# MLP weight staging with alternating homes for the fourth block, the first step of the residual scale moved to ScalarE, and an earlier high split in attention

A Trainium2 kernel in raw Bass, reviewed for correctness before it was run.

## The reference

~~~python
import math
import jax, jax.numpy as jnp
from jax import lax
import numpy as np
D_MODEL = 2048
BATCH = 1
SEQ = 512
DEPTH = 1
DEC_BATCH = 8
DEC_SEQ = 4
PAST_LEN = 4096
PAGE_SIZE = 128
N_MEM = 256
POOL_WIDTH = D_MODEL // 2
CONV_WIDTH = D_MODEL - POOL_WIDTH
POOL_WINDOWS = (2, 4, 8, 16)
N_POOL_GROUPS = len(POOL_WINDOWS)
POOL_GC = POOL_WIDTH // N_POOL_GROUPS
POOL_BUF = max(POOL_WINDOWS) - 1
CONV_K = 3
CONV_BUF = CONV_K - 1
N_CONV_HEADS = 8
IN_COLS = POOL_WIDTH + 3 * CONV_WIDTH
N_XHEADS = 4
XHEAD_DIM = D_MODEL // N_XHEADS
D_FF = 4 * D_MODEL
EPS = 1e-6
kernel_name = "hymba_pool_conv_memxattn_step"
def _rms(x, g):
    xf = x.astype(jnp.float32)
    y = xf * lax.rsqrt(jnp.mean(xf * xf, axis=-1, keepdims=True) + EPS)
    return (y * g.astype(jnp.float32)).astype(x.dtype)
def _pool_mixer(u_prev, u, pos0, w_pool, pool_scale):
    Bn, L, _ = u.shape
    ext = jnp.concatenate([u_prev, u], axis=1).astype(jnp.float32)
    cs = jnp.concatenate([jnp.zeros((Bn, 1, POOL_WIDTH), jnp.float32),
                          jnp.cumsum(ext, axis=1)], axis=1)
    end = cs[:, POOL_BUF + 1:POOL_BUF + 1 + L]
    pos = pos0 + jnp.arange(L)
    outs = []
    for g, w in enumerate(POOL_WINDOWS):
        sl = slice(g * POOL_GC, (g + 1) * POOL_GC)
        start = cs[:, POOL_BUF + 1 - w:POOL_BUF + 1 - w + L, sl]
        count = jnp.minimum(w, pos + 1).astype(jnp.float32)[None, :, None]
        mean = (end[..., sl] - start) / count
        d = (mean - u[..., sl].astype(jnp.float32)).astype(u.dtype)
        outs.append(jnp.einsum('blc,cd->bld', d, w_pool[g]))
    y = jnp.concatenate(outs, axis=-1) * pool_scale
    new_prev = jnp.concatenate([u_prev, u], axis=1)[:, -POOL_BUF:]
    return y, new_prev
def _conv_mixer(conv_prev, bg, cg, v, conv_w):
    L = v.shape[1]
    z = cg * v
    ext = jnp.concatenate([conv_prev, z], axis=1)
    c = conv_w[0] * ext[:, 0:L] + conv_w[1] * ext[:, 1:L + 1] + conv_w[2] * ext[:, 2:L + 2]
    return bg * c, ext[:, -CONV_BUF:]
def _mem_kv(mem, g_mem, w_k, w_v):
    m = _rms(mem, g_mem)
    Bn = mem.shape[0]
    k = (m @ w_k).reshape(Bn, N_MEM, N_XHEADS, XHEAD_DIM)
    v = (m @ w_v).reshape(Bn, N_MEM, N_XHEADS, XHEAD_DIM)
    return k, v
def _cross_attn(h, k, v, w_q, w_o):
    Bn, L, _ = h.shape
    q = (h @ w_q).reshape(Bn, L, N_XHEADS, XHEAD_DIM)
    s = jnp.einsum('blhd,bmhd->bhlm', q, k).astype(jnp.float32) / math.sqrt(XHEAD_DIM)
    p = jax.nn.softmax(s, axis=-1).astype(h.dtype)
    o = jnp.einsum('bhlm,bmhd->blhd', p, v).reshape(Bn, L, D_MODEL)
    return o @ w_o
def _layer(x, mem_k, mem_v, pool_prev, conv_prev, pos0,
           norm_mix, w_in, w_pool, pool_scale, conv_w, w_out,
           norm_attn, w_q, w_o, norm_mlp, w_up, w_down):
    h = _rms(x, norm_mix)
    proj = h @ w_in
    u = proj[..., :POOL_WIDTH]
    bg = proj[..., POOL_WIDTH:POOL_WIDTH + CONV_WIDTH]
    cg = proj[..., POOL_WIDTH + CONV_WIDTH:POOL_WIDTH + 2 * CONV_WIDTH]
    v = proj[..., POOL_WIDTH + 2 * CONV_WIDTH:]
    ya, new_pool = _pool_mixer(pool_prev, u, pos0, w_pool, pool_scale)
    yb, new_conv = _conv_mixer(conv_prev, bg, cg, v, conv_w)
    x = x + jnp.concatenate([ya, yb], axis=-1) @ w_out
    x = x + _cross_attn(_rms(x, norm_attn), mem_k, mem_v, w_q, w_o)
    hm = _rms(x, norm_mlp) @ w_up
    x = x + jnp.square(jax.nn.relu(hm)) @ w_down
    return x, new_pool, new_conv
def setup_inputs(seed: int = 0) -> dict:
    key = jax.random.key(seed)
    ks = jax.random.split(key, 24)
    f = jnp.float32
    n = lambda k, shape, s: jax.random.normal(k, shape, f) * s
    return {
        "x_prompt": n(ks[0], (BATCH, SEQ, D_MODEL), 1.0),
        "x_sample": n(ks[1], (DEC_BATCH, DEC_SEQ, D_MODEL), 1.0),
        "mem_prompt": n(ks[2], (BATCH, N_MEM, D_MODEL), 1.0),
        "cache_mem_k": n(ks[3], (DEPTH, DEC_BATCH, N_MEM, N_XHEADS, XHEAD_DIM), 1.0),
        "cache_mem_v": n(ks[4], (DEPTH, DEC_BATCH, N_MEM, N_XHEADS, XHEAD_DIM), 1.0),
        "state_pool": n(ks[5], (DEPTH, DEC_BATCH, POOL_BUF, POOL_WIDTH), 1.0),
        "state_conv": n(ks[6], (DEPTH, DEC_BATCH, CONV_BUF, CONV_WIDTH), 1.0),
        "norm_mix": 1.0 + n(ks[7], (DEPTH, D_MODEL), 0.05),
        "w_in": n(ks[8], (DEPTH, D_MODEL, IN_COLS), D_MODEL ** -0.5),
        "w_pool": n(ks[9], (DEPTH, N_POOL_GROUPS, POOL_GC, POOL_GC), POOL_GC ** -0.5),
        "pool_scale": 1.0 + n(ks[10], (DEPTH, POOL_WIDTH), 0.05),
        "conv_w": n(ks[11], (DEPTH, CONV_K, CONV_WIDTH), CONV_K ** -0.5),
        "w_out": n(ks[12], (DEPTH, D_MODEL, D_MODEL), D_MODEL ** -0.5),
        "norm_attn": 1.0 + n(ks[13], (DEPTH, D_MODEL), 0.05),
        "norm_mem": 1.0 + n(ks[14], (DEPTH, D_MODEL), 0.05),
        "w_q": n(ks[15], (DEPTH, D_MODEL, D_MODEL), D_MODEL ** -0.5),
        "w_k": n(ks[16], (DEPTH, D_MODEL, D_MODEL), D_MODEL ** -0.5),
        "w_v": n(ks[17], (DEPTH, D_MODEL, D_MODEL), D_MODEL ** -0.5),
        "w_o": n(ks[18], (DEPTH, D_MODEL, D_MODEL), D_MODEL ** -0.5),
        "norm_mlp": 1.0 + n(ks[19], (DEPTH, D_MODEL), 0.05),
        "w_up": n(ks[20], (DEPTH, D_MODEL, D_FF), D_MODEL ** -0.5),
        "w_down": n(ks[21], (DEPTH, D_FF, D_MODEL), D_FF ** -0.5),
        "norm_final": 1.0 + n(ks[22], (D_MODEL,), 0.05),
    }
def reference(x_prompt, x_sample, mem_prompt, cache_mem_k, cache_mem_v, state_pool, state_conv,
              norm_mix, w_in, w_pool, pool_scale, conv_w, w_out,
              norm_attn, norm_mem, w_q, w_k, w_v, w_o,
              norm_mlp, w_up, w_down, norm_final):
    xp, xs = x_prompt, x_sample
    pool_p, conv_p, memk_p, memv_p, pool_s, conv_s = [], [], [], [], [], []
    for l in range(DEPTH):
        lw = (norm_mix[l], w_in[l], w_pool[l], pool_scale[l], conv_w[l], w_out[l],
              norm_attn[l], w_q[l], w_o[l], norm_mlp[l], w_up[l], w_down[l])
        mk, mv = _mem_kv(mem_prompt, norm_mem[l], w_k[l], w_v[l])
        zp = jnp.zeros((xp.shape[0], POOL_BUF, POOL_WIDTH), xp.dtype)
        zc = jnp.zeros((xp.shape[0], CONV_BUF, CONV_WIDTH), xp.dtype)
        xp, npool, nconv = _layer(xp, mk, mv, zp, zc, 0, *lw)
        pool_p.append(npool); conv_p.append(nconv); memk_p.append(mk); memv_p.append(mv)
        xs, spool, sconv = _layer(xs, cache_mem_k[l], cache_mem_v[l], state_pool[l], state_conv[l],
                                  PAST_LEN, *lw)
        pool_s.append(spool); conv_s.append(sconv)
    y_prompt = _rms(xp, norm_final)
    y_sample = _rms(xs, norm_final)
    return (y_prompt, y_sample,
            jnp.stack(pool_p), jnp.stack(conv_p), jnp.stack(memk_p), jnp.stack(memv_p),
            jnp.stack(pool_s), jnp.stack(conv_s))
_drawn_inputs = setup_inputs
def setup_inputs(seed=0):
    import zlib
    import numpy as np
    out = dict(_drawn_inputs(seed))
    spreads = {}
    factors = {'norm_attn': 8.0}
    for name, (base, spread) in spreads.items():
        noise = np.random.default_rng([zlib.crc32(name.encode()), seed]).standard_normal(out[name].shape)
        drawn = base * np.exp(spread * noise) if base else spread * noise
        out[name] = __import__('jax').numpy.asarray(drawn.astype(out[name].dtype))
    for name, factor in factors.items():
        out[name] = (out[name] * factor).astype(out[name].dtype)
    return out
~~~

## The kernel before

This version passed the check below.

Parts that the change does not touch are left out, as marked.

~~~python
import concourse.bass as bass
from concourse import mybir
from contextlib import ExitStack, contextmanager
F32 = mybir.dt.float32
F32R = mybir.dt.float32r
ACT = mybir.ActivationFunctionType
ALU = mybir.AluOpType
AX = mybir.AxisListType
ds = bass.ds
P = 128
D = 2048
KT = D // P
SEQ, NB, DEC = 512, 8, 4
SAMPLE = NB * DEC
TOK = SEQ + SAMPLE
HALF = TOK // 2
CH = 8
MEM = 256
HEADS, HT = 4, 4
HD = HT * P
FF_CHUNKS = 8
WINDOWS = (16, 8, 4, 2)
PAD = 16
POOL_LINE = PAD + SEQ + NB * (PAD + DEC)
POOL_KEEP = 15
CPAD = 2
CONV_LINE = CPAD + SEQ + NB * (CPAD + DEC)
EPS = 1e-6
SCALE = float(HD) ** -0.5
RING = 4
UNIT = 1024
MEM_PIECES = ((0, 2), (2, 4), (4, 8), (8, 12), (12, 16))
G_MIX, G_ATTN, G_MEM, G_MLP, G_FINAL = (KT * n for n in range(5))
POOL_SCALE = 5 * KT
CONV_W = POOL_SCALE + CH
ONES = CONV_W + 3 * CH
IDENT = ONES + P
INV = IDENT + P
OWN = INV + PAD
PARAMS = OWN + 2 * SAMPLE
PHASES = [
# ... lines 42 to 60 left out
COUNTS = ("units", "tiles", "rounded", "values", "b", "a", "squares")
# ... lines 62 to 68 left out
START, TOTAL = starts()
UNITS = TOTAL["units"]
GROUPS = 4
SETS = 4
TURNS = 12
MLP = START["up_0"]["units"]
QUADS = 32
PRODUCTS = 7
SLOT_OF = (2, 3, 0, 1, 2, 3, 0)
FREED_BY = (3, 3, 3, 7, 4, 4, 4)
SOURCE_OF = (0, 1, 0, 4, 2, 1, 3)
SUM_OF = {2: 3, 3: 1, 4: 2, 5: 4}
STAGED_AT = (0, 1, 4, 5, 3, 2, 6)
HK = CH // 2
LAST = ((0, 0), (1, 0), (1, 1), (0, 1))
LAST_ORDER = (0, 1, 2, 4, 6, 3, 5)
ORDER = [p // 2 + CH * (p % 2) for p in range(KT)]
RELU_AT = (7, 4, 5, 6)
# ... lines 87 to 92 left out
class Steps:
# ... lines 94 to 103 left out
    @contextmanager
    def loop(self, first, last, each):
        before = self.base + self.n
        with self.eng.Fori(first, last) as i:
# ... lines 108 to 111 left out
def build(nc, weights, x_t, mem_t, params, cache_k, cache_v, pool_state, conv_state,
          y_t, k_t, v_out, pool_new, conv_new):
    ctx = ExitStack()
    with ctx:
# ... lines 116 to 123 left out
        A = at("inner_a", [P, KT, 2, TOK], F32R, a_at)
        B = at("inner_b", [P, CH, 2, TOK], F32R, b_at)
        MEMS = at("mem_split", [P, KT, 2, MEM], F32R, b_at)
        Q = at("queries", [P, KT, TOK], F32, b_at)
        a_half = a_at + CH * 2 * TOK * 4
        MEM_RAW = at("mem_raw", [P, KT, MEM], F32, a_half)
        x_at = room(KT * TOK * 4)
        X = at("residual", [P, KT, TOK], F32, x_at)
        RAW = at("unit_raw", [P, RING, UNIT], F32, room(RING * UNIT * 4))
        WHI = at("unit_high", [P, RING, UNIT], F32R, room(RING * UNIT * 4))
        WLO = at("unit_low", [P, RING, UNIT], F32R, room(RING * UNIT * 4))
        PAR = at("par", [P, PARAMS], F32, room(PARAMS * 4))
        RSTD_AT = room(TOK * 4)
        RSTD = at("rstd", [P, TOK], F32, RSTD_AT)
        SUMS = at("square_sums", [P, TOK], F32, room(TOK * 4))
        RSTDM = at("rstd_mem", [P, MEM + 2], F32, room((MEM + 2) * 4))
        t_at = room(5 * POOL_LINE * 4)
        TA, TB, TC, TD, TE = (at(f"temp_{n}", [P, POOL_LINE], F32, t_at + n * POOL_LINE * 4) for n in range(5))
        PSTATE = at("pool_state_in", [P, 2, NB * PAD], F32, room(2 * NB * PAD * 4))
        PNEW = at("pool_new_out", [P, 2, (NB + 1) * POOL_KEEP], F32, room(2 * (NB + 1) * POOL_KEEP * 4))
        CSTATE = at("conv_state_in", [P, CH, NB * CPAD], F32, room(CH * NB * CPAD * 4))
        cnew_at = room(CH * (NB + 1) * CPAD * 4)
        CNEW = at("conv_new_out", [P, CH, (NB + 1) * CPAD], F32, cnew_at)
        ROWMAX, NEGMAX, ROWSUM, ROWINV = (
            at(name, [P, 12], F32, room(48)) for name in ("row_max", "row_negmax", "row_sum", "row_inv"))
        assert place[0] <= nc.sbuf_usable_end, place[0]
        KV = at("kv_heads", [P, 2, UNIT], F32, a_half)
        CACHE_A = at("cache_ring_a", [P, 2, GROUPS, 512], F32, a_half + 8192)
        PTH = at("probs_turned_high", [P, 2, SEQ], F32R, a_half + 24576)
        PS = at("sample_probs_turned", [P, 2, 2, P], F32, a_half + 28672)
        OS = at("sample_out", [P, 2, HD], F32, a_half + 30720)
# ... lines 155 to 163 left out
        SUMW = at("unit_sum", [P, UNIT], F32, misc_at)
        UP_P1, UP_P6 = X[:, 0, 0:HALF], X[:, 1, 0:HALF]
        PARTIAL = at("partial", [P, 2, HALF], F32, x_at + 8 * TOK * 4)
        SCALE2 = X[:, 2:4, 0:HALF]
        XS = [X[:, 0:2, HALF:TOK], X[:, 2:4, HALF:TOK]]
        HM = at("hidden", [P, CH, HALF], F32, x_at + 4 * TOK * 4)
        SUM0 = at("unit_sum_first", [P, UNIT], F32, t_at + 2 * POOL_LINE * 4)
        STAGE = at("hidden_staged", [P, PRODUCTS, 2, HALF], F32R, x_at + 19584)
        STAGE_END = at("hidden_staged_last", [P, PRODUCTS, 2, HALF], F32R, slots_at[PRODUCTS - 1])
        SQ = at("squares_two", [P, 2, 2, TOK], F32, a_at)
        SQSUM = at("squares_sum", [P, 2, TOK], F32, a_at + 8704)
        RSTDF = at("rstd_final", [P, TOK], F32, a_at + 13056)
        FA, FB, FC = (at(f"final_{n}", [P, TOK], F32, a_at + 15232 + n * TOK * 4) for n in range(3))
        SCALE_E = at("scale_eps", [P, 2, HALF], F32, a_at + 30464)
        SQL = at("squares_last", [P, 4, 2, HALF], F32, a_at + 21760)
        x_kept = nc.dram_tensor("residual_kept", (KT, P, TOK), F32, kind="Internal").ap()
        scale_kept = nc.dram_tensor("scale_kept", (P, 2, HALF), F32, kind="Internal").ap()
        hidden7 = nc.dram_tensor("hidden_kept", (FF_CHUNKS, PRODUCTS, P, HK, 2, HALF), F32, kind="Internal").ap()
        CACHE_T = at("cache_ring_t", [P, 2, GROUPS, 512], F32, t_at)
        CACHE_LOW = at("cache_low_a", [P, SETS, GROUPS, 512], F32, a_at)
        CACHE_B = at("cache_low_b", [P, 2, GROUPS, 512], F32, b_at)
        PROBS = at("probs", [P, 12, MEM], F32, t_at)
        KEYS = at("keys_even", [P, UNIT], F32, t_at + 12288)
        PTL = at("probs_turned_low", [P, 2, SEQ], F32R, t_at + 12288)
        assert cnew_at - t_at >= 16384 and CH * 2 * TOK * 4 >= 34816
        M = ctx.enter_context(nc.psum_tensor("psum_main", [P, 4, 512], F32))
        S = ctx.enter_context(nc.psum_tensor("psum_side", [P, 4, 512], F32))
        def sem(name):
            return ctx.enter_context(nc.semaphore(name))
# ... lines 193 to 261 left out
        negmax_ready = sem("negmax_ready")
        exps = sem("exps")
        probs_ready = sem("probs_ready")
        turned = sem("turned")
        turned_out = sem("turned_out")
        turned_high = sem("turned_high")
        values_high = sem("values_high")
        values_split = sem("values_split")
        os_copied = sem("os_copied")
        pv_done = sem("pv_done")
        dve_steps = sem("dve_steps")
        block = ctx.enter_context(nc.Block())
        def stage(n):
            return STAGE if n < QUADS - 1 else STAGE_END
        def halves(ap):
            return ap.rearrange("p (a b) -> p a b", a=2)
        def pool_map_out(c):
            return (M, S)[c // 2 % 2][:, 2 * (c % 2):2 * (c % 2) + 2, 0:HALF]
        def turned_at(item):
            return item % 2
        def key_place(n):
            return (CACHE_T if n < 2 * SETS else CACHE_A)[:, n % 2]
        def value_place(g, m):
            if g == 0:
                return CACHE_LOW[:, m] if m < SETS else (CACHE_A if m < SETS + 2 else CACHE_B)[:, m % 2]
# ... lines 287 to 295 left out
        def _(sp):
            def load(turn, s):
                sp.dma_start(RAW[:, s, :], weights[turn * RING + s]).then_inc(raw_loaded[s], 16)
            mem_v = mem_t.rearrange("(k p) m -> p k m", p=P)
            load(0, 0)
# ... lines 301 to 310 left out
            for u in range(first // RING * RING, MLP):
                sp.wait_ge(split_ready, u + 1 - RING)
                source = u if u < first else first + ORDER[u - first]
                sp.dma_start(RAW[:, u % RING, :], weights[source]).then_inc(raw_loaded[u % RING], 16)
            def blocks(q):
                if q < QUADS:
# ... lines 317 to 323 left out
                return tuple(w[:, :, n:n + 512] for w in (first, second) for n in (0, 512))
            def into(q, tile):
                return tile if q < QUADS else tile.rearrange("p (u n) -> p u n", u=2)
            for q in range(2 * QUADS):
                w11, w12, w21, w22 = blocks(q)
                if q == 0:
                    sp.wait_ge(split_ready, MLP - 3)
                    sp.dma_start(into(q, RAW[:, 2, :]), w21).then_inc(mlp_raw[2], 16)
                    sp.wait_ge(psum_free, START["o_proj_1"]["tiles"] + 1)
                    sp.dma_start(into(q, SUM0[:, :]), w22).then_inc(mlp_raw[4], 16)
                    sp.wait_ge(split_ready, MLP - 1)
                    sp.dma_start(into(q, RAW[:, 0, :]), w11).then_inc(mlp_raw[0], 16)
                    sp.wait_ge(split_ready, MLP)
                    sp.dma_start(into(q, RAW[:, 1, :]), w12).then_inc(mlp_raw[1], 16)
                    sp.dma_start(into(q, RAW[:, 3, :]), w22).then_inc(mlp_raw[3], 16)
                else:
                    if q == 1:
                        sp.wait_ge(mlp_ready, 5)
                        sp.dma_start(into(q, RAW[:, 2, :]), w21).then_inc(mlp_raw[2], 16)
                    else:
                        sp.wait_ge(mlp_ready, PRODUCTS * (q - 1) + 4)
                        sp.dma_start(into(q, SUMW[:, :]), w22).then_inc(mlp_raw[4], 16)
                    if q > 1:
                        sp.wait_ge(mlp_ready, PRODUCTS * (q - 1) + 5)
                        sp.dma_start(into(q, RAW[:, 2, :]), w21).then_inc(mlp_raw[2], 16)
                    sp.wait_ge(mlp_sum, 4 * q)
                    sp.dma_start(into(q, RAW[:, 0, :]), w11).then_inc(mlp_raw[0], 16)
                    sp.wait_ge(mlp_ready, PRODUCTS * (q - 1) + 6)
                    sp.dma_start(into(q, RAW[:, 1, :]), w12).then_inc(mlp_raw[1], 16)
                    if q == 1:
                        sp.wait_ge(scale_ready, 1)
                        sp.wait_ge(sums_done, 4)
                        sp.dma_start(into(q, SUMW[:, :]), w22).then_inc(mlp_raw[4], 16)
                    sp.wait_ge(mlp_ready, PRODUCTS * q)
                    sp.dma_start(into(q, RAW[:, 3, :]), w22).then_inc(mlp_raw[3], 16)
            y_v = y_t.rearrange("h p t n -> p h t n")
            for h, pieces in ((0, ((0, 4, 1), (4, 8, 2), (8, 12, 3), (12, KT, 4))),
                              (1, ((0, 4, 5), (4, 8, 6), (8, 12, 7), (12, 14, 8), (14, KT, 9)))):
                for t0, t1, count_ready in pieces:
                    sp.wait_ge(y_ready, count_ready)
                    sp.dma_start(y_v[:, h, t0:t1, :], X[:, t0:t1, h * HALF:h * HALF + HALF]).then_inc(y_stored, 16)
            sp.wait_ge(y_stored, 16 * 9)
        @block.gpsimd
        def _(pool):
            x_v = x_t.rearrange("(k p) n -> p k n", p=P)
            pool.wait_ge(mem_loaded[len(MEM_PIECES) - 1], 16)
            def load_x(n):
# ... lines 371 to 474 left out
            for q in range(QUADS - 2):
# ... lines 476 to 480 left out
                if q == KT + 4:
                    pool.wait_ge(scale_ready, 4)
                    pool.dma_start(scale_kept, XS[0]).then_inc(scale_stored, 16)
                if q == KT + 6:
# ... lines 485 to 513 left out
        def _(act):
            def convert(u):
                turn, s = u
                act.wait_ge(raw_loaded[s], turn * 16 + 16)
                act.activation(WHI[:, s, :], RAW[:, s, :], ACT.Copy).then_inc(high_ready, 1)
            def convert_next(u):
                act.wait_ge(units_used, count(u))
                convert(later(u, RING))
            def root(n, source):
                act.wait_ge(var_ready, n + 1)
                act.activation(TD[:, 0:source.shape[1]], source, ACT.Abs_reciprocal_sqrt).then_inc(root_ready, 1)
            def square(k, n, source, width):
                act.wait_ge(summed, n - 1)
                act.activation((TA, TB)[k % 2][:, 0:width], source, ACT.Square).then_inc(squared, 1)
            def round_a(t, gain):
                act.activation(A[:, t, 0, :], X[:, t, :], ACT.Identity, scale=PAR[:, gain + t:gain + t + 1]) \
# ... lines 530 to 534 left out
            for n, (k0, k1) in enumerate(MEM_PIECES):
                act.wait_ge(mem_loaded[n], 16)
                for k in range(k0, k1):
                    act.activation(MEMS[:, k, 0, :], MEM_RAW[:, k, :], ACT.Identity,
                                   scale=PAR[:, G_MEM + k:G_MEM + k + 1]).then_inc(rounded, 1)
                if n in (2, 4):
                    convert((0, n // 2))
            for k in range(CH):
                if k >= 2:
                    act.wait_ge(summed, k - 1)
                act.activation((TA, TB)[k % 2][:, 0:2 * MEM].rearrange("p (a m) -> p a m", a=2),
                               MEM_RAW[:, 2 * k:2 * k + 2, :], ACT.Square).then_inc(squared, 1)
                if k == 1:
                    convert((0, 3))
# ... lines 549 to 570 left out
            for g in range(4):
# ... lines 572 to 575 left out
                for n in range(2):
                    c = 2 * g + n
                    act.activation(halves(B[:, c, 0, :]), pool_map_out(c), ACT.Identity,
                                   scale=PAR[:, POOL_SCALE + c:POOL_SCALE + c + 1]).then_inc(rounded, 1)
                if g % 2 == 1:
                    convert_next(unit("pool_map", 0, g // 2))
# ... lines 582 to 609 left out
            def attend(g, held):
                def split_values(j):
                    act.wait_ge(values_loaded[j], 16 * (g + 1))
                    act.wait_ge(units_used, START[f"o_proj_{g}"]["units"])
                    act.activation(WHI[:, j, :], KV[:, j, :], ACT.Copy).then_inc(values_high, 1)
                def high_turned(j, tt):
                    item = TURNS * g + (1, 7)[j] + tt
                    if (g or j) and tt == 0:
# ... lines 618 to 628 left out
                        e = 2 * j + r
                        act.activation(PROBS[:, e, :], S[:, 2 + j, r * MEM:r * MEM + MEM], ACT.Exp,
                                       bias=NEGMAX[:, e:e + 1], scale=SCALE,
                                       accum_out=ROWSUM[:, e:e + 1]).then_inc(exps, 1)
                for p in range(8):
                    act.wait_ge(negmax_ready, 10 * g + p + 3)
                    act.activation(PROBS[:, 4 + p, :], M[:, p % 4, 0:MEM], ACT.Exp, bias=NEGMAX[:, 4 + p:5 + p],
                                   scale=SCALE, accum_out=ROWSUM[:, 4 + p:5 + p]).then_inc(exps, 1)
                    if p == 5:
                        split_values(0)
                    if p == 6:
                        high_turned(0, 0)
                for tt in (1, 2, 3):
                    high_turned(0, tt)
                tiles = A if g == 0 else B
                def high_prompt(c):
                    act.wait_ge(pv_done, 8 * g + c + 1)
                    act.activation(tiles[:, c, 0, 0:SEQ], M[:, c % 4, 0:SEQ], ACT.Copy).then_inc(rounded, 1)
                def high_samples(j):
                    item = TURNS * g + (6, 11)[j]
                    act.wait_ge(turned, item + 1)
                    act.activation(tiles[:, HT * j:HT * j + HT, 0, SEQ:TOK],
                                   S[:, turned_at(item), 0:P].rearrange("p (c n) -> p c n", c=HT),
                                   ACT.Copy).then_inc(rounded, 1)
                high_prompt(0)
# ... lines 654 to 667 left out
                convert_held(1)
            attend(0, [unit("q_proj", 0, n) for n in (30, 31)])
            down("o_proj_0", groups=3)
            for n in (12, 13):
                convert_next(unit("o_proj_0", 0, n))
            attend(1, [unit("o_proj_0", 0, n) for n in (14, 15)])
            s1 = START["o_proj_1"]
            def high(q, i):
                taken = operand(q, i)
                slot, source = SLOT_OF[i], SOURCE_OF[taken]
                if taken in SUM_OF:
                    act.wait_ge(mlp_sum, 4 * q + SUM_OF[taken])
                else:
                    act.wait_ge(mlp_raw[source], 16 * (q + 1))
                before = PRODUCTS * q + i - FREED_BY[i]
                if before >= 0:
                    act.wait_ge(mlp_used, before + 1)
                else:
                    act.wait_ge(units_used, MLP - (2, 1, 4, 3)[slot] + 1)
                raw = RAW[:, source, :] if source < 4 else SUMW[:, :] if q else SUM0[:, :]
                act.activation(WHI[:, slot, :], raw, ACT.Copy).then_inc(mlp_high, 1)
            def high_tokens(i, k, source):
                act.activation(X7[i][:, k, 0, :], source, ACT.Copy).then_inc(tok_high[i], 1)
            def high_first(p):
                act.wait_ge(h_ready, p + 1)
                high_tokens(p % 2, p // 2, X[:, ORDER[p], 0:HALF])
            def high_mixed(k):
                for i, n in ((3, 1), (2, 3)):
                    act.wait_ge(tok_raw, 4 * k + n)
                    high_tokens(i, k, X7RAW[i][:, k, 1, :])
            def high_late(i, g):
                k, later_k = slice(4 * g, 4 * g + 4), slice(CH + 4 * g, CH + 4 * g + 4)
                act.wait_ge(units_used, MLP)
                if i == 6:
                    act.wait_ge(sums_done, 4)
                    act.wait_ge(mlp_ready, 4)
                act.wait_ge(tok_raw, 4 * (4 * g + 4))
                high_tokens(i, k, {4: X[:, k, HALF:TOK], 5: X[:, later_k, HALF:TOK], 6: X[:, later_k, 0:HALF]}[i])
            for p in range(KT):
# ... lines 707 to 719 left out
            def chain(q):
                return M[:, 2 * (q % 2), 0:HALF] if q < QUADS else M[:, 2 * (q % 2):2 * (q % 2) + 2, 0:HALF]
            def copy_out(q, i, out, source):
                act.wait_ge(mlp_used, PRODUCTS * q + i + 1)
                act.activation(out, source, ACT.Copy).then_inc(act_read, 1)
            def rectify(q, n, count_read, sign):
                act.wait_ge(dve_read, 3 * q + count_read)
                act.activation(HM[:, RELU_AT[n], :], HM[:, RELU_AT[n], :], ACT.Relu, scale=sign).then_inc(relu_done, 1)
            def gain(t, n0, n1):
                act.activation(X[:, t, n0:n1], X[:, t, n0:n1], ACT.Identity, scale=PAR[:, G_FINAL + t:G_FINAL + t + 1]) \
                    .then_inc(gained, 1)
            copy_out(0, 0, UP_P1, chain(0))
            high(0, 4)
            high_first(KT - 1)
            high_mixed(CH - 1)
            for g in range(2):
                high_late(4, g)
            copy_out(0, 2, UP_P6, chain(0))
            for g in range(2):
                high_late(5, g)
            rectify(0, 0, 1, 1.0)
            copy_out(0, 3, UP_P1, S[:, 2, 0:HALF])
            high(0, 5)
            for g in range(2):
                high_late(6, g)
            high(0, 6)
# ... lines 746 to 748 left out
            for q in range(1, 2 * QUADS + 1):
                n, ahead = q - 1, q < 2 * QUADS
                tail = q <= QUADS
                if tail:
                    act.wait_ge(mlp_used, PRODUCTS * q)
                    act.activation(HM[:, RELU_AT[1], :], chain(n), ACT.Relu, scale=-1.0).then_inc(act_read, 1)
                    rectify(n, 3, 3, 1.0)
                if ahead:
# ... lines 757 to 761 left out
                if tail:
# ... lines 763 to 766 left out
                    act.activation(HM[:, 0, :], HM[:, 7, :], ACT.Square)
                    act.activation(HM[:, 1:4, :], HM[:, 4:7, :], ACT.Square).then_inc(hid_ready, 1)
                if ahead:
                    high(q, 4)
# ... lines 771 to 774 left out
                if 0 <= g < 3:
                    for pair in range(2):
# ... lines 777 to 780 left out
                        act.activation(SQSUM[:, :, :] if t == 0 else SQ[:, pair, :, :], X[:, t:t + 2, :],
                                       ACT.Square).then_inc(sq_made, 1)
                        act.wait_ge(sq_made, 2 * g + pair + 1)
                        for tile in (t, t + 1):
# ... lines 785 to 803 left out
            def last_squares(piece):
                row, l = LAST[piece]
                act.wait_ge(last_read, (2, 7, 9, 10)[piece])
                act.activation(SQL[:, piece, :, :], X[:, 12 + 2 * row:14 + 2 * row, l * HALF:l * HALF + HALF],
                               ACT.Square).then_inc(sq_made, 1)
            def last_gain(piece):
                row, l = LAST[piece]
# ... lines 811 to 829 left out
        def _(dve):
# ... lines 831 to 838 left out
            def add_squares(k, n, out, width):
                dve.wait_ge(squared, n + 1)
                dve.wait_ge(summed, n)
                dve.tensor_tensor(out[:, 0:width], out[:, 0:width], (TA, TB)[k % 2][:, 0:width], ALU.add) \
                    .then_inc(summed, 1)
            def rstd(n, source, out, flat):
                dve.wait_ge(sums_done, n + 1)
                dve.tensor_scalar(out, source, 1.0 / D, EPS, ALU.mult, ALU.add).then_inc(var_ready, 1)
                width = flat.shape[1]
                y, z = TD[:, 0:width], TE[:, 0:width]
# ... lines 849 to 888 left out
            s0 = START["k_proj"]
            def key_tile(i, j, more=True, first=False):
                t = i * 4 + j
                if j >= 2 or not isinstance(i, int) or i:
# ... lines 893 to 931 left out
            for c in range(CH):
# ... lines 933 to 940 left out
                dve.tensor_tensor(own(TA)[:, :, PAD:PAD + DEC], by_row(ps[:, 1, SEQ - HALF:HALF]),
                                  by_row(RSTD[:, SEQ:TOK]), ALU.mult).then_inc(psum_free, 1)
                dve.wait_ge(pool_loaded[c % 2], 16 * (c // 2 + 1))
                steps.then(dve.tensor_copy(own(TA)[:, :, 0:PAD], by_row(PSTATE[:, c % 2, :])))
# ... lines 945 to 978 left out
            def add_to_residual(u, t, j):
                product(u)
                dve.tensor_tensor(halves(X[:, t, :]), M[:, 2 * (j % 2):2 * (j % 2) + 2, 0:HALF],
                                  halves(X[:, t, :]), ALU.add).then_inc(psum_free, 1)
            def down(name, extra=0):
                with dve.Fori(0, 4) as i:
# ... lines 985 to 1039 left out
            def query_tile(i, j, more=True):
# ... lines 1041 to 1043 left out
                dve.tensor_tensor(halves(Q[:, i * 2 + j, :]), M[:, 2 * j:2 * j + 2, 0:HALF],
                                  halves(RSTD[:, :]), ALU.mult).then_inc(psum_free, 1)
                if more:
                    convert_next(unit("q_proj", i, 2 * j + 1))
# ... lines 1048 to 1052 left out
            def attend(g, held):
# ... lines 1054 to 1074 left out
                def copy_turned_samples(j):
# ... lines 1076 to 1079 left out
                    dve.tensor_copy(PS[:, :, :, :].rearrange("p a r n -> p (a r n)"), S[:, turned_at(item), :]) \
                        .then_inc(turned_out, 1)
                def low_turned(j, tt):
                    item = TURNS * g + (1, 7)[j] + tt
                    dve.wait_ge(turned_high, 8 * g + HT * j + tt + 1)
                    dve.tensor_tensor(PTL[:, :, tt * P:tt * P + P],
                                      S[:, turned_at(item), 0:2 * P].rearrange("p (a b) -> p a b", a=2),
# ... lines 1087 to 1156 left out
                    add_to_residual(u, i * 4 + j, j)
                    convert_next(u)
            for j in range(4):
                u = unit("o_proj_0", 3, j)
                add_to_residual(u, 12 + j, j)
                if j < 2:
                    convert_next(u)
            attend(1, [unit("o_proj_0", 0, n) for n in (14, 15)])
            s1 = START["o_proj_1"]
            def low(q, i):
                slot, source = SLOT_OF[i], SOURCE_OF[operand(q, i)]
                dve.wait_ge(mlp_high, PRODUCTS * q + i + 1)
                raw = RAW[:, source, :] if source < 4 else SUMW[:, :] if q else SUM0[:, :]
                dve.tensor_tensor(WLO[:, slot, :], raw, WHI[:, slot, :].bitcast(F32), ALU.subtract) \
                    .then_inc(mlp_ready, 1)
            def sum_1(q):
                dve.wait_ge(mlp_raw[2], 16 * (q + 1))
                dve.wait_ge(mlp_raw[4], 16 * (q + 1))
                total = SUMW[:, :] if q else SUM0[:, :]
                dve.tensor_tensor(total, total, RAW[:, 2, :], ALU.add).then_inc(mlp_sum, 1)
            def sum_3(q):
                dve.wait_ge(mlp_raw[0], 16 * (q + 1))
                dve.wait_ge(mlp_sum, 4 * q + 1)
                dve.tensor_tensor(RAW[:, 2, :], RAW[:, 2, :], RAW[:, 0, :], ALU.add).then_inc(mlp_sum, 1)
            def sum_2(q):
                dve.wait_ge(mlp_sum, 4 * q + 2)
                dve.tensor_tensor(RAW[:, 0, :], RAW[:, 0, :], SUMW[:, :] if q else SUM0[:, :], ALU.add).then_inc(mlp_sum, 1)
            def sum_4(q):
                dve.wait_ge(mlp_sum, 4 * q + 3)
                dve.tensor_tensor(RAW[:, 1, :], RAW[:, 1, :], RAW[:, 0, :], ALU.add).then_inc(mlp_sum, 1)
            def normalise_tile(p):
                t = ORDER[p]
                dve.wait_ge(x_spilled[p % 2], 16 * (p // 2 + 1))
                dve.scalar_tensor_tensor(X[:, t, :], X[:, t, :], PAR[:, G_MLP + t:G_MLP + t + 1], RSTD[:, :],
                                         ALU.mult, ALU.mult).then_inc(h_ready, 1)
            def b_block(j, l, k):
                return X[:, CH * j + k, l * HALF:l * HALF + HALF]
            def low_tokens(i, k, n, source=None):
                dve.wait_ge(tok_high[i], n)
                dve.tensor_tensor(X7[i][:, k, 1, :], X7RAW[i][:, k, 1, :] if source is None else source,
                                  X7[i][:, k, 0, :].bitcast(F32), ALU.subtract).then_inc(tok_ready[i], 1)
            def mix_tokens(k):
                t1, t2 = X7RAW[3][:, k, 1, :], X7RAW[2][:, k, 1, :]
                dve.wait_ge(h_ready, 2 * k + 2)
                dve.tensor_tensor(t1, b_block(0, 0, k), b_block(0, 1, k), ALU.subtract).then_inc(tok_raw, 1)
                dve.tensor_tensor(b_block(0, 1, k), b_block(1, 1, k), b_block(0, 1, k), ALU.subtract) \
                    .then_inc(tok_raw, 1)
                dve.wait_ge(tok_raw, 4 * k + 2)
                dve.scalar_tensor_tensor(t2, b_block(0, 1, k), -1.0, b_block(0, 0, k), ALU.mult, ALU.subtract) \
                    .then_inc(tok_raw, 1)
                dve.wait_ge(tok_raw, 4 * k + 3)
                dve.wait_ge(tok_ready[1], k + 1)
                dve.scalar_tensor_tensor(b_block(1, 0, k), t2, -1.0, b_block(1, 0, k), ALU.mult, ALU.subtract) \
                    .then_inc(tok_raw, 1)
            def low_mixed(k):
                low_tokens(3, k, k + 1)
                low_tokens(2, k, k + 1)
            def low_late(i, g):
                k, later_k = slice(4 * g, 4 * g + 4), slice(CH + 4 * g, CH + 4 * g + 4)
                low_tokens(i, k, g + 1, {4: X[:, k, HALF:TOK], 5: X[:, later_k, HALF:TOK],
                                         6: X[:, later_k, 0:HALF]}[i])
            def scale_begin():
                dve.scalar_tensor_tensor(SCALE2, halves(RSTD[:, :]), 1.0 / D, halves(RSTD[:, :]),
                                         ALU.mult, ALU.mult).then_inc(scale_ready, 1)
            for p in range(KT - 1):
                u = unit("o_proj_1", 0, p)
                add_to_residual(u, ORDER[p], p)
                if p < KT - RING:
                    convert_next(u)
                if p >= KT - 3:
                    low(0, p - (KT - 3))
                if p < KT - 2:
                    add_squares(p, p + s1["squares"], SUMS, TOK)
                if p:
                    normalise_tile(p - 1)
                if p == KT - 2:
# ... lines 1233 to 1239 left out
                    low_tokens(0, p // 2, p // 2 + 1, b_block(0, 0, p // 2))
                if p == KT - 4:
                    sum_1(0)
                if p == KT - 3:
                    sum_3(0)
            normalise_tile(KT - 2)
            add_to_residual(unit("o_proj_1", 0, KT - 1), ORDER[KT - 1], KT - 1)
            low_mixed(CH - 2)
            low_tokens(0, CH - 1, CH, b_block(0, 0, CH - 1))
            low(0, 2)
            low(0, 3)
            normalise_tile(KT - 1)
            scale_begin()
            low_tokens(1, CH - 1, CH, b_block(1, 0, CH - 1))
            mix_tokens(CH - 1)
            low_mixed(CH - 1)
            low(0, 4)
            for g in range(2):
                low_late(4, g)
            def scale_squared():
                dve.wait_ge(sums_done, 4)
                dve.wait_ge(scale_ready, 1)
                for h in range(2):
                    dve.scalar_tensor_tensor(SCALE2[:, h, :], S[:, 1 + 2 * h, 0:HALF], D * EPS, SCALE2[:, h, :],
                                             ALU.add, ALU.mult).then_inc(scale_ready, 1)
            def scale_residual(t):
                dve.wait_ge(xs_loaded[t % 2], 16 * (t // 2 + 1))
                dve.wait_ge(scale_ready, 3)
                dve.tensor_tensor(XS[t % 2], XS[t % 2], SCALE2, ALU.mult).then_inc(xs_scaled, 1)
            def scale_eps():
                dve.wait_ge(xs_stored[0], 16 * KT // 2)
                dve.scalar_tensor_tensor(XS[0], SCALE2, EPS, SCALE2, ALU.mult, ALU.mult).then_inc(scale_ready, 1)
            def chain(q):
                return M[:, 2 * (q % 2), 0:HALF] if q < QUADS else M[:, 2 * (q % 2):2 * (q % 2) + 2, 0:HALF]
            def read_up(q, i, n, bank, partial, count_act, sign):
                dve.wait_ge(mlp_used, PRODUCTS * q + i + 1)
                dve.wait_ge(act_read, 4 * q + count_act)
                if q:
                    dve.wait_ge(hid_ready, q)
                    if n >= 2:
                        dve.wait_ge(stage_ready, 2 * q)
                dve.tensor_tensor(HM[:, RELU_AT[n], :], bank, partial, ALU.add).then_inc(dve_read, 1)
            def mix_hidden(n):
                dve.wait_ge(hid_ready, n + 1)
# ... lines 1284 to 1307 left out
            def add_pair(g, pair):
                dve.wait_ge(sq_made, 2 * g + pair + 1)
                if 2 * g + pair > 1:
                    dve.wait_ge(sq_added, 2 * g + pair - 1)
                dve.tensor_tensor(SQSUM[:, :, :], SQSUM[:, :, :], SQ[:, pair, :, :], ALU.add).then_inc(sq_added, 1)
            def last_add(count, producer, made, tiles, l, bank, op):
                dve.wait_ge(producer, made)
# ... lines 1315 to 1318 left out
            def last_added(piece, count):
# ... lines 1320 to 1322 left out
                dve.tensor_tensor(SQSUM[:, :, l:l + HALF], SQSUM[:, :, l:l + HALF], SQL[:, piece, :, :],
                                  ALU.add).then_inc(sq_added, 1)
            b2, b3 = S[:, 0:2, 0:HALF], S[:, 2:4, 0:HALF]
            last_chain = chain(2 * QUADS - 1)
# ... lines 1327 to 1426 left out
            def variance(n, h):
                dve.wait_ge(sums_done, 5 + n)
                dve.scalar_tensor_tensor(RSTDF[:, last_half(h)], S[:, h, 0:HALF], 1.0 / D, SCALE_E[:, h, :],
                                         ALU.mult, ALU.add).then_inc(var_ready, 1)
            def newton(n, h):
                half = last_half(h)
# ... lines 1433 to 1461 left out
        def _(pe):
            ones, ident = PAR[:, ONES:ONES + P], PAR[:, IDENT:IDENT + P]
            def split_products(outs, weights_at, inner, first, last):
                passes = [(WHI, 0), (WHI, 1), (WLO, 0)]
                for n, (w, part) in enumerate(passes):
# ... lines 1467 to 1469 left out
                return ins
            def multiply(u, m, tiles, k0, first, last, ready=None):
                pe.wait_ge(split_ready, count(u))
                outs = [M[:, 2 * m + h, 0:HALF] for h in range(2)]
# ... lines 1474 to 1482 left out
            def up_tile(name, extra, n, t, ready=None, between=None):
# ... lines 1484 to 1488 left out
                multiply(unit(name, extra, n + 1), m, A, CH, False, True, ready)
            def up(name, tiles, extra=0, t0=None, first=0):
                t0 = START[name]["tiles"] if t0 is None else t0
                with pe.Fori(first, tiles // 2) as i:
                    for j in range(2):
                        up_tile(name, i + extra, 2 * j, i * 2 + j + t0)
            def down(name, tiles, ready, extra=0, t0=None, apart=False):
# ... lines 1496 to 1504 left out
                with pe.Fori(1 if apart else 0, 4) as i:
                    group(i, range(4))
            def sum_squares(n, squares, halves=(0, 1)):
                pe.wait_ge(summed, squares)
                for h in halves:
# ... lines 1510 to 1622 left out
            def attend(g):
# ... lines 1624 to 1643 left out
                def turn_sample_probs(j):
# ... lines 1645 to 1650 left out
                    ins.then_inc(turned, 1)
                def turn_probs(j, tt):
                    e = 4 + 4 * j + tt
                    pe.wait_ge(probs_ready, 12 * g + e + 1)
# ... lines 1655 to 1748 left out
            def product(q, i, out, start):
                slot = SLOT_OF[i]
                pe.wait_ge(mlp_ready, PRODUCTS * q + i + 1)
                for m in range(1 if q < QUADS else 2):
                    bank = out if q < QUADS else out[:, m, :]
# ... lines 1754 to 1826 left out
            def last_product(p, out, start, read=(), parts=False):
                q, slot = 2 * QUADS - 1, SLOT_OF[p]
                pe.wait_ge(mlp_ready, PRODUCTS * q + p + 1)
                moving = B7[(FF_CHUNKS - 1) % 2][LAST_ORDER[p]]
                for m in range(2):
# ... lines 1832 to 1917 left out
def kernel(**inputs):
# ... lines 1919 to 1923 left out
    args = [nc.dram_tensor(name, a.shape, F32, kind="ExternalInput").ap() for name, a in arrays.items()]
    outs = {"y_t": (2, P, KT, HALF), "k_t": (KT, P, MEM), "v_out": (4, 2, P, 512),
            "pool_new": (CH, P, (NB + 1) * POOL_KEEP), "conv_new": (P, CH, (NB + 1) * CPAD)}
    args += [nc.dram_tensor(name, shape, F32, kind="ExternalOutput").ap() for name, shape in outs.items()]
# ... lines 1928 to 1939 left out
~~~

## The change

The seven-product MLP loaded weight block w22 twice per quad: once to be summed in place, once to be kept for its own product. The change loads it once from quad 1 on. `SUMW` and `RAW[:, 3, :]` swap roles each quad, so from quad 2 on w22 lands where the previous quad's first sum has been consumed, and the new sum goes where the previous quad's w22 was. The starting value of the residual scale moves from VectorE to ScalarE as one Square activation, and one more transposed probability tile is rounded before the last exponential. The aim is less DMA traffic and less VectorE work.

~~~diff
--- before.py
+++ after.py
@@ -270,8 +270,14 @@
         os_copied = sem("os_copied")
         pv_done = sem("pv_done")
         dve_steps = sem("dve_steps")
         block = ctx.enter_context(nc.Block())
+        def landed_22(q):
+            return (mlp_raw[4], 16 * (q // 2 + 2)) if q % 2 else (mlp_raw[3], 16 * (q // 2 + 1))
+        def place_22(q):
+            return SUMW[:, :] if q % 2 else RAW[:, 3, :]
+        def place_1(q):
+            return RAW[:, 3, :] if q % 2 else SUMW[:, :] if q else SUM0[:, :]
         def stage(n):
             return STAGE if n < QUADS - 1 else STAGE_END
         def halves(ap):
             return ap.rearrange("p (a b) -> p a b", a=2)
@@ -341,9 +347,9 @@
                         sp.wait_ge(mlp_ready, 5)
                         sp.dma_start(into(q, RAW[:, 2, :]), w21).then_inc(mlp_raw[2], 16)
                     else:
                         sp.wait_ge(mlp_ready, PRODUCTS * (q - 1) + 4)
-                        sp.dma_start(into(q, SUMW[:, :]), w22).then_inc(mlp_raw[4], 16)
+                        sp.dma_start(into(q, place_22(q)), w22).then_inc(mlp_raw[3 + q % 2], 16)
                     if q > 1:
                         sp.wait_ge(mlp_ready, PRODUCTS * (q - 1) + 5)
                         sp.dma_start(into(q, RAW[:, 2, :]), w21).then_inc(mlp_raw[2], 16)
                     sp.wait_ge(mlp_sum, 4 * q)
@@ -352,11 +358,9 @@
                     sp.dma_start(into(q, RAW[:, 1, :]), w12).then_inc(mlp_raw[1], 16)
                     if q == 1:
                         sp.wait_ge(scale_ready, 1)
                         sp.wait_ge(sums_done, 4)
-                        sp.dma_start(into(q, SUMW[:, :]), w22).then_inc(mlp_raw[4], 16)
-                    sp.wait_ge(mlp_ready, PRODUCTS * q)
-                    sp.dma_start(into(q, RAW[:, 3, :]), w22).then_inc(mlp_raw[3], 16)
+                        sp.dma_start(into(q, place_22(q)), w22).then_inc(mlp_raw[3 + q % 2], 16)
             y_v = y_t.rearrange("h p t n -> p h t n")
             for h, pieces in ((0, ((0, 4, 1), (4, 8, 2), (8, 12, 3), (12, KT, 4))),
                               (1, ((0, 4, 5), (4, 8, 6), (8, 12, 7), (12, 14, 8), (14, KT, 9)))):
                 for t0, t1, count_ready in pieces:
@@ -637,9 +641,10 @@
                     if p == 5:
                         split_values(0)
                     if p == 6:
                         high_turned(0, 0)
-                for tt in (1, 2, 3):
+                        high_turned(0, 1)
+                for tt in (2, 3):
                     high_turned(0, tt)
                 tiles = A if g == 0 else B
                 def high_prompt(c):
                     act.wait_ge(pv_done, 8 * g + c + 1)
@@ -676,16 +681,18 @@
                 taken = operand(q, i)
                 slot, source = SLOT_OF[i], SOURCE_OF[taken]
                 if taken in SUM_OF:
                     act.wait_ge(mlp_sum, 4 * q + SUM_OF[taken])
+                elif source == 3:
+                    act.wait_ge(*landed_22(q))
                 else:
                     act.wait_ge(mlp_raw[source], 16 * (q + 1))
                 before = PRODUCTS * q + i - FREED_BY[i]
                 if before >= 0:
                     act.wait_ge(mlp_used, before + 1)
                 else:
                     act.wait_ge(units_used, MLP - (2, 1, 4, 3)[slot] + 1)
-                raw = RAW[:, source, :] if source < 4 else SUMW[:, :] if q else SUM0[:, :]
+                raw = RAW[:, source, :] if source < 3 else place_22(q) if source == 3 else place_1(q)
                 act.activation(WHI[:, slot, :], raw, ACT.Copy).then_inc(mlp_high, 1)
             def high_tokens(i, k, source):
                 act.activation(X7[i][:, k, 0, :], source, ACT.Copy).then_inc(tok_high[i], 1)
             def high_first(p):
@@ -729,8 +736,10 @@
                 act.activation(X[:, t, n0:n1], X[:, t, n0:n1], ACT.Identity, scale=PAR[:, G_FINAL + t:G_FINAL + t + 1]) \
                     .then_inc(gained, 1)
             copy_out(0, 0, UP_P1, chain(0))
             high(0, 4)
+            act.wait_ge(tok_raw, 4 * 4)
+            act.activation(SCALE2, halves(RSTD[:, :]), ACT.Square, scale=float(D) ** -0.5).then_inc(scale_ready, 1)
             high_first(KT - 1)
             high_mixed(CH - 1)
             for g in range(2):
                 high_late(4, g)
@@ -1165,23 +1174,27 @@
             s1 = START["o_proj_1"]
             def low(q, i):
                 slot, source = SLOT_OF[i], SOURCE_OF[operand(q, i)]
                 dve.wait_ge(mlp_high, PRODUCTS * q + i + 1)
-                raw = RAW[:, source, :] if source < 4 else SUMW[:, :] if q else SUM0[:, :]
+                raw = RAW[:, source, :] if source < 3 else place_22(q) if source == 3 else place_1(q)
                 dve.tensor_tensor(WLO[:, slot, :], raw, WHI[:, slot, :].bitcast(F32), ALU.subtract) \
                     .then_inc(mlp_ready, 1)
             def sum_1(q):
                 dve.wait_ge(mlp_raw[2], 16 * (q + 1))
-                dve.wait_ge(mlp_raw[4], 16 * (q + 1))
-                total = SUMW[:, :] if q else SUM0[:, :]
-                dve.tensor_tensor(total, total, RAW[:, 2, :], ALU.add).then_inc(mlp_sum, 1)
+                if q == 0:
+                    dve.wait_ge(mlp_raw[4], 16)
+                    first = SUM0[:, :]
+                else:
+                    dve.wait_ge(*landed_22(q))
+                    first = place_22(q)
+                dve.tensor_tensor(place_1(q), first, RAW[:, 2, :], ALU.add).then_inc(mlp_sum, 1)
             def sum_3(q):
                 dve.wait_ge(mlp_raw[0], 16 * (q + 1))
                 dve.wait_ge(mlp_sum, 4 * q + 1)
                 dve.tensor_tensor(RAW[:, 2, :], RAW[:, 2, :], RAW[:, 0, :], ALU.add).then_inc(mlp_sum, 1)
             def sum_2(q):
                 dve.wait_ge(mlp_sum, 4 * q + 2)
-                dve.tensor_tensor(RAW[:, 0, :], RAW[:, 0, :], SUMW[:, :] if q else SUM0[:, :], ALU.add).then_inc(mlp_sum, 1)
+                dve.tensor_tensor(RAW[:, 0, :], RAW[:, 0, :], place_1(q), ALU.add).then_inc(mlp_sum, 1)
             def sum_4(q):
                 dve.wait_ge(mlp_sum, 4 * q + 3)
                 dve.tensor_tensor(RAW[:, 1, :], RAW[:, 1, :], RAW[:, 0, :], ALU.add).then_inc(mlp_sum, 1)
             def normalise_tile(p):
@@ -1214,11 +1227,8 @@
             def low_late(i, g):
                 k, later_k = slice(4 * g, 4 * g + 4), slice(CH + 4 * g, CH + 4 * g + 4)
                 low_tokens(i, k, g + 1, {4: X[:, k, HALF:TOK], 5: X[:, later_k, HALF:TOK],
                                          6: X[:, later_k, 0:HALF]}[i])
-            def scale_begin():
-                dve.scalar_tensor_tensor(SCALE2, halves(RSTD[:, :]), 1.0 / D, halves(RSTD[:, :]),
-                                         ALU.mult, ALU.mult).then_inc(scale_ready, 1)
             for p in range(KT - 1):
                 u = unit("o_proj_1", 0, p)
                 add_to_residual(u, ORDER[p], p)
                 if p < KT - RING:
@@ -1248,9 +1258,8 @@
             low_tokens(0, CH - 1, CH, b_block(0, 0, CH - 1))
             low(0, 2)
             low(0, 3)
             normalise_tile(KT - 1)
-            scale_begin()
             low_tokens(1, CH - 1, CH, b_block(1, 0, CH - 1))
             mix_tokens(CH - 1)
             low_mixed(CH - 1)
             low(0, 4)
~~~

## The check

The check is the build for the chip, then a run in the instruction-level simulator with its race detector on. The run must end, and the outputs must be finite and agree with the reference within bounds. The ways it can end:

A. it passes
B. a data race: two accesses to the same memory (SBUF, PSUM or DRAM) that nothing orders, a PSUM bank conflict among them
C. a semaphore race: a wait that different increments can meet, or an increment or clear that is not ordered with a wait and can change what the wait sees
D. deadlock or hang: instructions wait on each other for ever, whether the build finds the cycle, the simulator stops, or the run times out
E. NaN or inf turns up in an output or on the way
F. wrong values: finite, but they differ from the reference by more than the check allows
G. a read of memory that was never written or still holds another tile's data, or an access out of bounds
H. the build refuses the kernel: no space, an operand or instruction that the hardware rules do not allow, or a check of the builder such as low-precision accumulation
I. the chip stops the program with an error

## The review, before the run

**The swapped buffers, most risk.** For q ≥ 2, `place_22(q)` equals `place_1(q-1)`: `RAW[:, 3, :]` for even q, `SUMW` for odd q. The load waits for `mlp_ready` at `PRODUCTS * (q - 1) + 4`, so `low(q-1, 3)` has finished. That is the last reader of the old sum. `sum_2(q-1)` must precede product 2, and `high(q-1, 3)` precedes its `low`. This is the wait that already guarded `SUMW`.

In the other direction, `place_1(q)` equals `place_22(q-1)`. `sum_1(q)` overwrites w22 of the previous quad, which `high(q-1, 6)` and `low(q-1, 6)` read. No semaphore in `sum_1` says this. It holds only if VectorE issues `low(q-1, 6)` first; that `low` waits on `mlp_high` for product 6, which also covers ScalarE's read.

The steady VectorE loop is among the omitted lines. The loads point the right way: w21 is requested only after `low(q-1, 4)`, and at q = 1 `SUMW` only after `low(0, 5)`. So `sum_1(q)` belongs naturally behind the last `low`. The opposite order would be a race with ScalarE's read. This place deserves the least trust.

**DMA counts.**
- `mlp_raw[3]` gets 16 at q = 0, 2, 4, …; `landed_22` asks 16, 32, 48.
- `mlp_raw[4]` gets 16 for `SUM0`, then 16 at each odd q; `landed_22(1)` = 32 and `landed_22(3)` = 48.
- `landed_22(63)` = 528, which is 33 × 16.
- Each load on a semaphore is issued only after the previous one there was consumed. For example, q = 2 needs `mlp_ready` 11, which lies past `high(0, 6)`. No wait can be met by a mixture.
- The dropped wait `PRODUCTS * q` guarded only the removed reload; the next trip's first wait is stronger.
- In the last quad, `LAST_ORDER` puts w22 before the sum. They sit in different buffers and no load follows.

**First `SUMW` load and RSTD.** The waits on `scale_ready` and `sums_done` suggest that `SUMW` lies over `RSTD` and `SUMS`. Formerly `scale_ready` 1 also implied that every `normalise_tile` had finished, because `scale_begin` ran on VectorE. Now it covers ScalarE's read, but no longer `normalise_tile(KT - 1)`. SP has already waited for `mlp_ready` 6, and `low(0, 5)` follows `normalise_tile(KT - 1)`, so the remaining reads are covered.

**SCALE2 written by ScalarE.** It covers the first halves of X tiles 2 and 3. `mix_tokens` adds 4 to `tok_raw` per k, so 16 means k = 2 and 3 are through, including the third operation that reads `b_block(0, 0, k)`. `low_tokens(0, k)` should precede that mix, as the k = 7 tail shows. `high_first(4)` and `high_first(6)` are earlier on ScalarE. `high_late(4)` reads only second halves.

`scale_squared` waits for `scale_ready` 1, and VectorE's own increments come after, so the count stays unambiguous. The awaited `tok_raw` 16 does not depend on the new instruction, so no cycle appears. Numerically, (RSTD·D^-0.5)² is RSTD²/D. The Trainium skill's ScalarE activation page lists the multiply-add before the lookup and Square among its functions; Square is already used here.

**Attention.** `high_turned(0, 1)` is item 12g+2 in side bank 0, which item 12g used for sample probabilities. Its transpose needs row e = 5, exponentiated at p = 1, and the bank released by VectorE's `copy_turned_samples(0)`. If VectorE waited for the eighth exponential before that copy, ScalarE, TensorE and VectorE would lock. The old code already placed item 12g+1 before that exponential, but in the other bank, so it does not prove this. The VectorE order is not shown. The order of `turned_high` increments is unchanged, and the new read and the last exponential use different PSUM tensors.

**Safe elsewhere.** `high` and `low` choose the same buffer for sources 3 and 4. q = 0 still uses `SUM0` in place with `RAW[:, 3, :]` kept. Shapes and dtypes are unchanged, and nothing new is read unwritten.

Chances: A 0.73, B 0.10, C 0.02, D 0.08, E 0.01, F 0.04, G 0.01, H 0.01, I 0.00.

Forecast: A.

## The result

The version failed with a data race.

~~~text
RaceCondition: Single-core race (core 0)
WRITE(unit_raw_55) without proper synchronization with prior op READ(unit_raw_55) which is DVE instruction #919, but this WRITE is only synchronized with DVE instructions through #917.
Prior Instruction I-6514 : DVE TensorTensor wait:S[mlp_high]>=7 out=[dt.float32r@unit_low_57_set:[[4096, 128], [1, 1024]]] in=[dt.float32@unit_raw_55_set+3072:[[4096, 128], [1, 1024]], dt.float32@unit_high_56_set:[[4096, 128], [1, 1024]]] op=AluOpType.subtract  update:S[mlp_ready]++1
Current Instruction I-6526 : DVE TensorTensor wait:S[mlp_raw_4]>=32 out=[dt.float32@unit_raw_55_set+3072:[[4096, 128], [1, 1024]]] in=[dt.float32@unit_sum_108_set:[[1024, 128], [1, 1024]], dt.float32@unit_raw_55_set+2048:[[4096, 128], [1, 1024]]] op=AluOpType.add  update:S[mlp_sum]++1
~~~

## The repair

A later version passed the same check. Against the failing version:

~~~diff
--- before.py
+++ after.py
@@ -1179,18 +1179,19 @@
                 dve.tensor_tensor(WLO[:, slot, :], raw, WHI[:, slot, :].bitcast(F32), ALU.subtract) \
                     .then_inc(mlp_ready, 1)
             def sum_1(q):
                 dve.wait_ge(mlp_raw[2], 16 * (q + 1))
                 if q == 0:
                     dve.wait_ge(mlp_raw[4], 16)
                     first = SUM0[:, :]
                 else:
                     dve.wait_ge(*landed_22(q))
+                    dve.wait_ge(mlp_ready, PRODUCTS * q)
                     first = place_22(q)
                 dve.tensor_tensor(place_1(q), first, RAW[:, 2, :], ALU.add).then_inc(mlp_sum, 1)
             def sum_3(q):
                 dve.wait_ge(mlp_raw[0], 16 * (q + 1))
                 dve.wait_ge(mlp_sum, 4 * q + 1)
                 dve.tensor_tensor(RAW[:, 2, :], RAW[:, 2, :], RAW[:, 0, :], ALU.add).then_inc(mlp_sum, 1)
             def sum_2(q):
                 dve.wait_ge(mlp_sum, 4 * q + 2)
                 dve.tensor_tensor(RAW[:, 0, :], RAW[:, 0, :], place_1(q), ALU.add).then_inc(mlp_sum, 1)
~~~

## Why

**The fault.** In quad 1, VectorE overwrites `RAW[:, 3, :]` without a wait that proves its own earlier read of that buffer complete. The write is the changed line `dve.tensor_tensor(place_1(q), first, RAW[:, 2, :], ALU.add)`. The read is in `low`.

**Matching the message.** The prior instruction waits for `mlp_high` >= 7. In `low` the wait is `PRODUCTS * q + i + 1`, so this is `low(0, 6)`. Its input at `+3072` of `unit_raw` is unit 3 of 1024 elements, `RAW[:, 3, :]`, which is `place_22(0)`.

The current instruction waits for `mlp_raw_4` >= 32. `landed_22(1)` gives 16 * (0 + 2) = 32, so this is `sum_1(1)`. It reads `unit_sum` and `RAW[:, 2, :]`, and writes `place_1(1)`, again `RAW[:, 3, :]`. VectorE therefore reads the buffer and later writes it.

**What the waits cover.** `sum_1(1)` waits only for two loads.
- SP issues w21 after `sp.wait_ge(mlp_ready, 5)`.
- SP issues w22 into `SUMW` later in its stream, past the wait for `PRODUCTS * (q - 1) + 6`, which is 6.

Of the printed `mlp_ready` waits behind these loads, 6 is the highest. It stands for `low(0, 5)`. The read is `low(0, 6)`, which raises the count to 7, so these waits stop one increment short. The message too stops short of the read, "only synchronized with DVE instructions through #917" against a read at #919, though no printed line shows which instruction #917 is.

**How the change opened it.** Before, a DMA refilled `RAW[:, 3, :]`, behind `sp.wait_ge(mlp_ready, PRODUCTS * q)`, and `sum_1` added in place in `SUMW`. The change gave the rewriting of `RAW[:, 3, :]` to VectorE on odd quads. It deleted that wait together with the reload and put nothing equivalent in `sum_1`.

**The repair.** The one added line, `dve.wait_ge(mlp_ready, PRODUCTS * q)`, removes the fault. In the code shown only `low` increments `mlp_ready`, seven times a quad. At q = 1 the wait is for 7, which needs `low(0, 6)` to have completed. It adds a real ordering and so cures the fault; it does not merely quiet the check. It stands only in the `else` branch, because q = 0 adds in place in `SUM0`.

The repair touches nothing else. The new DMA counts, the Square into `SCALE2` and the earlier `high_turned(0, 1)` are all unchanged in the version that passed, so none of them caused a failure of this check.

**Not settled.** The detector reported quad 1 only. For q >= 2 the printed loads that feed `sum_1` prove `mlp_ready` only to `PRODUCTS * (q - 1) + 5`, two short of `PRODUCTS * q`. Whether other VectorE waits in the omitted loop would have covered those trips is not run. The instructions between the two in the message are not identified either.

## On a chip

No harm on a chip is shown: both instructions are on VectorE and the read comes first, and the Trainium skill's TensorE page calls that engine's queue strict FIFO. The skill's VectorE page measures same-engine hazards for a read after a write, and gives no measurement for a write after a read like this one. The run shows only the checker's objection.

## The review in hindsight

The review forecast A and missed the fault, though it named the right buffer, the right pair of instructions and the missing semaphore. The step that went wrong is "It holds only if VectorE issues `low(q-1, 6)` first". It assumed that issue order on one engine is enough, and the only race it named there was with ScalarE's read.

The printed code hinted that it might not be. In `mix_tokens`, `dve.wait_ge(tok_ready[1], k + 1)` stands before the write of `b_block(1, 0, k)`, which `low_tokens(1, k, …)` reads on the same engine: the same hazard, with a wait. `sum_3` likewise waits for `mlp_sum` from `sum_1`. The hint is not uniform: the second operation of `mix_tokens` overwrites `b_block(0, 1, k)` straight after the first has read it, with no wait between, in a version that passed.

The review also had the numbers. It wrote that at q = 1 `SUMW` comes only after `low(0, 5)`, which is a count of 6, while the last reader of `RAW[:, 3, :]` brings 7.

A second slip is "The dropped wait `PRODUCTS * q` guarded only the removed reload; the next trip's first wait is stronger." That later wait orders a later load and does nothing for `sum_1(q)`. The buffer had a new writer in the same quad, and that writer needed the wait.

## What to carry to other kernels

When a buffer's writer moves from a DMA to an engine, find the wait that guarded the old writer and check that the new writer has one as strong. Under this race detector, issue order on one engine did not cover this read and the later overwrite, so look for a wait between such a pair; the adjacent pair in `mix_tokens` passed without one, so what the detector accepts is not settled here. Trace each wait of the new writer back to the highest semaphore count it proves, and compare that with the count raised by the buffer's last reader: here it was 6 against 7.
